# Cross-partition reduction and broadcast of the adaLN modulation rows moved from PE/ACT/DVE matmuls to Pool accumulate-DMAs

A Trainium2 kernel in raw Bass, reviewed for correctness before it was run.

## The reference

~~~python
import jax, jax.numpy as jnp
from jax import lax
import numpy as np
D_MODEL = 1024
BATCH = 1
SEQ = 512
DEPTH = 1
CHUNK = 64
CONV_W = D_MODEL
CONV_A_K = 3
LRU_W = D_MODEL
LRU_HEADS = 8
LRU_BW = LRU_W // LRU_HEADS
CONV_B_K = 4
LRU_C = 8.0
D_FF = 4 * D_MODEL
N_MOD = 6
N_IN = 3 * CONV_W + 2 * LRU_W + 2 * D_MODEL
EPS = 1e-6
SPLITS = (CONV_W, 2 * CONV_W, 3 * CONV_W, 3 * CONV_W + LRU_W,
          3 * CONV_W + 2 * LRU_W, 3 * CONV_W + 2 * LRU_W + D_MODEL)
kernel_name = "hybrid_shortconv_rglru_sandwich_adaln"
def rms_norm(x, g):
    xf = x.astype(jnp.float32)
    y = xf * lax.rsqrt(jnp.mean(xf * xf, axis=-1, keepdims=True) + EPS)
    return (y * g.astype(jnp.float32)).astype(x.dtype)
def causal_dwconv(x, w, b):
    k_w = w.shape[0]
    s = x.shape[1]
    xp = jnp.pad(x, ((0, 0), (k_w - 1, 0), (0, 0)))
    y = b
    for k in range(k_w):
        y = y + xp[:, k:k + s, :] * w[k]
    return y
def block_diag_linear(x, w, b):
    bsz, s, _ = x.shape
    xh = x.reshape(bsz, s, LRU_HEADS, LRU_BW)
    y = jnp.einsum("bshi,hij->bshj", xh, w).reshape(bsz, s, LRU_W)
    return y + b
def _lin_combine(left, right):
    a1, b1 = left
    a2, b2 = right
    return a1 * a2, a2 * b1 + b2
def chunked_linear_scan(a, b):
    bsz, s, w = a.shape
    n = s // CHUNK
    a_c = a.reshape(bsz, n, CHUNK, w)
    b_c = b.reshape(bsz, n, CHUNK, w)
    a_cum, h_loc = lax.associative_scan(_lin_combine, (a_c, b_c), axis=2)
    def step(h_prev, inp):
        a_k, h_k = inp
        h_full = h_k + a_k * h_prev[:, None, :]
        return h_full[:, -1, :], h_full
    h0 = jnp.zeros((bsz, w), a.dtype)
    _, hs = lax.scan(step, h0, (jnp.swapaxes(a_cum, 0, 1), jnp.swapaxes(h_loc, 0, 1)))
    return jnp.swapaxes(hs, 0, 1).reshape(bsz, s, w)
def rg_lru(x, w_r, b_r, w_i, b_i, lam):
    xf = x.astype(jnp.float32)
    r = jax.nn.sigmoid(block_diag_linear(xf, w_r.astype(jnp.float32), b_r.astype(jnp.float32)))
    i = jax.nn.sigmoid(block_diag_linear(xf, w_i.astype(jnp.float32), b_i.astype(jnp.float32)))
    log_a = -LRU_C * r * jax.nn.softplus(-lam.astype(jnp.float32))
    a = jnp.exp(log_a)
    mult = jnp.sqrt(-jnp.expm1(2.0 * log_a))
    h = chunked_linear_scan(a, mult * (i * xf))
    return h.astype(x.dtype)
def hybrid_mixer(h, w_in, conv_a_w, conv_a_b, w_a_out, conv_b_w, conv_b_b,
                 w_gate_r, b_gate_r, w_gate_i, b_gate_i, lru_lambda, w_b_out, w_o):
    proj = h @ w_in
    b_a, c_a, v_a, x_b, g_b, u_a, u_b = jnp.split(proj, SPLITS, axis=-1)
    y_a = b_a * causal_dwconv(c_a * v_a, conv_a_w, conv_a_b)
    x_b = causal_dwconv(x_b, conv_b_w, conv_b_b)
    y_b = rg_lru(x_b, w_gate_r, b_gate_r, w_gate_i, b_gate_i, lru_lambda) * jax.nn.gelu(g_b)
    m = jax.nn.sigmoid(u_a) * (y_a @ w_a_out) + jax.nn.sigmoid(u_b) * (y_b @ w_b_out)
    return m @ w_o
def sq_relu_mlp(h, w_up, w_down):
    return jnp.square(jax.nn.relu(h @ w_up)) @ w_down
def setup_inputs(seed: int = 0) -> dict:
    key = jax.random.key(seed)
    ks = jax.random.split(key, 24)
    L, D = DEPTH, D_MODEL
    f32 = jnp.float32
    def nrm(k, shape, scale):
        return jax.random.normal(k, shape, f32) * scale
    u = jax.random.uniform(ks[15], (L, LRU_W), f32, 0.9, 0.999)
    return {
        "x": nrm(ks[0], (BATCH, SEQ, D), 1.0),
        "c": nrm(ks[1], (BATCH, D), 1.0),
        "w_mod": nrm(ks[2], (L, D, N_MOD * D), 0.5 * D ** -0.5),
        "b_mod": nrm(ks[3], (L, N_MOD * D), 0.02),
        "g_pre_mix": 1.0 + nrm(ks[4], (L, D), 0.02),
        "g_post_mix": 1.0 + nrm(ks[5], (L, D), 0.02),
        "w_in": nrm(ks[6], (L, D, N_IN), D ** -0.5),
        "conv_a_w": nrm(ks[7], (L, CONV_A_K, CONV_W), CONV_A_K ** -0.5),
        "conv_a_b": nrm(ks[8], (L, CONV_W), 0.02),
        "w_a_out": nrm(ks[9], (L, CONV_W, D), CONV_W ** -0.5),
        "conv_b_w": nrm(ks[10], (L, CONV_B_K, LRU_W), CONV_B_K ** -0.5),
        "conv_b_b": nrm(ks[11], (L, LRU_W), 0.02),
        "w_gate_r": nrm(ks[12], (L, LRU_HEADS, LRU_BW, LRU_BW), LRU_BW ** -0.5),
        "b_gate_r": nrm(ks[13], (L, LRU_W), 0.02),
        "w_gate_i": nrm(ks[14], (L, LRU_HEADS, LRU_BW, LRU_BW), LRU_BW ** -0.5),
        "b_gate_i": nrm(ks[16], (L, LRU_W), 0.02),
        "lru_lambda": jnp.log(u) - jnp.log1p(-u),
        "w_b_out": nrm(ks[17], (L, LRU_W, D), LRU_W ** -0.5),
        "w_o": nrm(ks[18], (L, D, D), D ** -0.5),
        "g_pre_mlp": 1.0 + nrm(ks[19], (L, D), 0.02),
        "g_post_mlp": 1.0 + nrm(ks[20], (L, D), 0.02),
        "w_mlp_up": nrm(ks[21], (L, D, D_FF), D ** -0.5),
        "w_mlp_down": nrm(ks[22], (L, D_FF, D), D_FF ** -0.5),
    }
def reference(x, c, w_mod, b_mod, g_pre_mix, g_post_mix, w_in, conv_a_w, conv_a_b,
              w_a_out, conv_b_w, conv_b_b, w_gate_r, b_gate_r, w_gate_i, b_gate_i,
              lru_lambda, w_b_out, w_o, g_pre_mlp, g_post_mlp, w_mlp_up, w_mlp_down):
    c_act = jax.nn.silu(c)
    for l in range(DEPTH):
        mod = (c_act @ w_mod[l] + b_mod[l])[:, None, :]
        sh_m, sc_m, gt_m, sh_f, sc_f, gt_f = jnp.split(mod, N_MOD, axis=-1)
        h = rms_norm(x, g_pre_mix[l]) * (1.0 + sc_m) + sh_m
        y = hybrid_mixer(h, w_in[l], conv_a_w[l], conv_a_b[l], w_a_out[l],
                         conv_b_w[l], conv_b_b[l], w_gate_r[l], b_gate_r[l],
                         w_gate_i[l], b_gate_i[l], lru_lambda[l], w_b_out[l], w_o[l])
        x = x + gt_m * rms_norm(y, g_post_mix[l])
        h = rms_norm(x, g_pre_mlp[l]) * (1.0 + sc_f) + sh_f
        y = sq_relu_mlp(h, w_mlp_up[l], w_mlp_down[l])
        x = x + gt_f * rms_norm(y, g_post_mlp[l])
    return x
_drawn_inputs = setup_inputs
def setup_inputs(seed=0):
    import zlib
    import numpy as np
    out = dict(_drawn_inputs(seed))
    spreads = {}
    factors = {'g_pre_mix': 5.911,
     'g_post_mix': 8.0,
     'conv_a_b': 64.0,
     'conv_b_b': 64.0,
     'b_gate_r': 200.0,
     'b_gate_i': 200.0,
     'g_pre_mlp': 28.139,
     'g_post_mlp': 104.964}
    for name, (base, spread) in spreads.items():
        noise = np.random.default_rng([zlib.crc32(name.encode()), seed]).standard_normal(out[name].shape)
        drawn = base * np.exp(spread * noise) if base else spread * noise
        out[name] = __import__('jax').numpy.asarray(drawn.astype(out[name].dtype))
    for name, factor in factors.items():
        out[name] = (out[name] * factor).astype(out[name].dtype)
    return out
~~~

## The kernel before

This version passed the check below.

Parts that the change does not touch are left out, as marked.

~~~python
import concourse.bass as bass
from concourse import mybir
from contextlib import ExitStack
def hybrid_layer_kernel(nc, x, c, w_mod, b_mod, g_pre_mix, g_post_mix, w_in, conv_a_w, conv_a_b,
                        w_a_out, conv_b_w, conv_b_b, w_gate_r, b_gate_r, w_gate_i, b_gate_i,
                        lru_lambda, w_b_out, w_o, g_pre_mlp, g_post_mlp, w_mlp_up, w_mlp_down, out):
    f32 = mybir.dt.float32
    f32r = mybir.dt.float32r
    ALU = mybir.AluOpType
    ACT = mybir.ActivationFunctionType
    AX = mybir.AxisListType
    ds = bass.ds
    P = 128
    SEQ, D = x.shape[1], x.shape[2]
    NB = D // P
    TB = SEQ // P
    FB = w_mlp_up.shape[2] // P
    HALF = D // 2
    KA, KB = conv_a_w.shape[1], conv_b_w.shape[1]
    EPS = 1e-6
    LRU_C = 8.0
    RING = 4
    GROUPS = ((0, 1), (2, 3), (4, 5), (6, 7))
    PE_ROWS = 4
    N_FIRST, W0_RING = 6, 4
    U_GATE, U_BOUT, U_WO, U_UP = 4 * NB, 8 * NB, 9 * NB, 10 * NB
    NCONV = RING
    NPAIR = (FB - NCONV) // 2
    U_DOWN = U_UP + NCONV
    QUAD, TOK = NB // 2 * P, SEQ // 2
    PRODUCTS, SPLITS = 7, 4
    KHALF = FB // 2
    GROUP = 4
    DGROUPS = KHALF // GROUP
    CHUNKS = 2 * DGROUPS
    w_in_v = w_in[0].rearrange("(k p) n -> p k n", p=P)
    w_a_v = w_a_out[0].rearrange("(k p) n -> p k n", p=P)
    w_b_v = w_b_out[0].rearrange("(k p) n -> p k n", p=P)
    w_o_v = w_o[0].rearrange("(k p) n -> p k n", p=P)
    w_up_v = w_mlp_up[0].rearrange("(k p) n -> p k n", p=P)
    w_dn_v = w_mlp_down[0].rearrange("(k p) n -> p k n", p=P)
    w_mod_v = w_mod[0].rearrange("(k p) n -> p k n", p=P)
    w_sums = nc.dram_tensor("w_dn_sums", (4, CHUNKS, P, 2, HALF), f32, kind="Internal").ap()
    x_v = x[0].rearrange("(t p) d -> p t d", p=P)
    out_v = out[0].rearrange("(t p) d -> p t d", p=P)
    COL_B, COL_C, COL_V, COL_XB, COL_G, COL_UA, COL_UB = [j * D for j in range(7)]
    ctx = ExitStack()
    with ctx:
        def sem(name):
            return ctx.enter_context(nc.semaphore(name))
        def sb(name, shape, dt=f32):
            return ctx.enter_context(nc.sbuf_tensor(name, shape, dt))
# ... lines 53 to 66 left out
        KIB = 1024
        ROW = SEQ * 4
# ... lines 69 to 72 left out
        arena = ctx.enter_context(nc.sbuf_tensor("arena", [P, arena_bytes // 4], f32))
        O_XS, O_HT, O_YA, O_YB, O_RING, O_RAW, O_HM, O_MB, O_MR, O_GS = [
# ... lines 75 to 92 left out
        w_hi = at("w_hi", [P, RING, D], O_RING, f32r)
        w_lo = at("w_lo", [P, RING, D], O_RING + 16 * KIB, f32r)
        raw = at("raw", [P, RING, D], O_RAW)
        xnt = at("xnt", [P, NB, SEQ], O_HM)
        hm = at("hm", [P, NB, SEQ], O_HM)
        modb = at("modb", [P, 4 * D], O_MB)
        modb_lo = at("modb_lo", [P, 4 * D], O_MB, f32r)
        modb_hi = at("modb_hi", [P, HALF], O_XS + (NB - 1) * ROW, f32r)
        modb_hi_last = at("modb_hi_last", [P, HALF], O_HT, f32r)
        modraw = at("modraw", [P, 2, 2, HALF], O_MR)
        g_bc = at("g_bc", [P, 2, D], O_MR)
        gel = at("gel", [P, SEQ], O_GS)
        sig_a = at("sig_a", [P, SEQ], O_GS + ROW)
        picked = at("picked", [P, HALF // P, P], O_GS)[:, :, :]
        M0_BUFS = 14
# ... lines 108 to 160 left out
        ps = ctx.enter_context(nc.psum_tensor("ps", [P, 8, HALF], f32))
        B_R, B_I, B_T0, B_T1 = 4, 5, 6, 7
        C_GX, C_BS, C_BC, NEARLY = 0, NB, 2 * NB, 3 * NB
        C_GM, C_AB, C_BB, C_BR, C_BI, C_LAM, C_AW = [NEARLY + i * NB for i in range(7)]
        C_BW = C_AW + KA * NB
        NCOL = C_BW + KB * NB
# ... lines 167 to 271 left out
        yb_hi_ready = sem("yb_hi_ready")
        yb_lo_ready = sem("yb_lo_ready")
        siga_ready = sem("siga_ready")
        m_part = sem("m_part")
        sigb_ready = sem("sigb_ready")
        mod_acc = sem("mod_acc")
        mod_hi_ready = sem("mod_hi_ready")
        mod_lo_ready = sem("mod_lo_ready")
        mod_sum = sem("mod_sum")
        mod_copied = sem("mod_copied")
        diag_step = sem("diag_step")
        colf_ready = sem("colf_ready")
        gm_ready = sem("gm_ready")
        bout_scaled = sem("bout_scaled")
        m_f32 = sem("m_f32")
        m_hi_ready = sem("m_hi_ready")
# ... lines 288 to 335 left out
        SP_STEPS = 16
        WO_ORDER = [0, 1, 2, RING, 3, RING + 1, RING + 2, RING + 3]
        WO_FRONT, WO_BACK = {RING: 0, RING + 1: 2, RING + 2: 3, RING + 3: RING + 2}, {RING: 1, RING + 1: RING, RING + 2: RING + 1}
# ... lines 339 to 344 left out
        FIRST_BANK = ((0, 1, 2, 7), (3, 4, 5, 6))
        FIRST_DONE = ((1, 2, 3, 7), (4, 5, 6, 8))
        X_BANKS = 6
        X_LATE = {6: 4, 7: 5}
        FIRST_UNITS = ((0, 4, 0), (1, 0, 0), (2, 2, 0), (0, 5, 1), (1, 1, 1), (2, 3, 1))
        def bank(n, j):
            return FIRST_BANK[n][j] if isinstance(n, int) else j
        def done(n, j):
            return FIRST_DONE[n][j] if isinstance(n, int) else 4 * n + j + 1
        def gate_banks(n):
# ... lines 355 to 359 left out
        def wait(eng, semaphore, count):
            if not isinstance(count, int) or count > 0:
                eng.wait_ge(semaphore, count)
        def mm3(dst, l_hi, l_lo, r_hi, r_lo, first, last, chained=False):
            nc.tensor.matmul(dst, l_hi, r_hi, start=first, stop=False, skip_group_check=chained)
            nc.tensor.matmul(dst, l_hi, r_lo, start=False, stop=False, skip_group_check=chained)
# ... lines 366 to 374 left out
        D_BANK = (DR1, DR3, DR2, DR1, DR1, DR2, DR1)
        D_END = DGROUPS * D_A22
        Z_ORDER = (2, 3, 0, 1)
        SUMS = (D_S1, D_S2, D_S3, D_S4)
        RAW_SLOTS = RING + CHUNKS
        RAW_Y = (2, 6, 0, 4, 1, 5, 3, 7)
# ... lines 381 to 388 left out
            k = KHALF * upper + 2 * c
            return w_dn_v[:, k:k + 2, right * HALF:(right + 1) * HALF]
        DOWN_PART = {D_A11: (0, 0), D_A12: (1, 0), D_A22: (1, 1)}
        def chunk_rows(i):
            p, c = divmod(i, CHUNKS)
            return w_sums[SUMS.index(p), c] if p in SUMS else w_dn_part(*DOWN_PART[p], c)
        def sums_count(n):
            return 32 * n
        def sum_pieces():
            first = {D_S1: (0, 1), D_S3: (0, 0)}
            added = {D_S1: (1, 1), D_S2: (0, 0), D_S4: (1, 0), D_S3: (0, 1)}
            before = {D_S2: D_S1, D_S4: D_S2}
            for p in SUMS:
# ... lines 402 to 407 left out
        HD_PART = {D_A11: (0, 0), D_A12: (1, 0), D_S1: (0, 0), D_S2: (0, 0), D_S3: (0, 1), D_A22: (0, 0), D_S4: (1, 1)}
        HSUM_ORDER = (D_S1, D_S3, D_S2, D_A22)
# ... lines 410 to 420 left out
        SUMMED_WITH = {D_S3: D_S1, D_A12: D_A11, D_S4: D_S2}
# ... lines 422 to 560 left out
        def _(pool):
            nc.gpsimd.memset(ident[:, :], 0.0).then_inc(const_ready, 1)
            pool.wait_ge(const_ready, 1)
            nc.gpsimd.affine_select(out=ident[:, :], in_=ident[:, :], compare_op=ALU.not_equal, fill=1.0,
                                    base=0, pattern=[[-1, P]], channel_multiplier=1).then_inc(const_ready, 1)
            nc.gpsimd.memset(ones[:, :], 1.0).then_inc(const_ready, 1)
            nc.gpsimd.memset(eps_t[:, :], EPS).then_inc(const_ready, 1)
            def first_units_lo(k):
                pool.wait_ge(w0_hi_ready, k + 1)
                nc.gpsimd.tensor_tensor(w0_lo[:, k % W0_RING, :], raw0[:, k, :],
                                        w0_hi[:, k % W0_RING, :].bitcast(f32), ALU.subtract).then_inc(w0_lo_ready, 1)
            def input_lo(k):
                pool.wait_ge(h_hi, k + 1)
                nc.gpsimd.tensor_tensor(ht_lo[:, k, :], xnt[:, k, :], ht_hi[:, k, :].bitcast(f32), ALU.subtract).then_inc(h_lo, 1)
            first_units_lo(0)
            pool.wait_ge(h_lo, 1)
            input_lo(1)
            first_units_lo(1)
            for g in range(1, len(GROUPS)):
# ... lines 580 to 583 left out
                first_units_lo(k1)
            pool.wait_ge(mod0_sum, len(GROUPS))
            nc.gpsimd.memset(xbp[:, 0:KB - 1], 0.0).then_inc(const_ready, 1)
            nc.gpsimd.memset(cvp[:, 0:KA - 1], 0.0).then_inc(const_ready, 1)
            pieces = list(sum_pieces())
            def sum_piece(n):
                dst, start, more = pieces[n]
                wait(pool, sums_in, sums_count(n))
                pool.dma_start(dst, start).then_inc(sums_in, 16)
                pool.wait_ge(sums_in, sums_count(n) + 16)
                pool.dma_start(dst, more, accum_op=ALU.add).then_inc(sums_in, 16)
            for i in range(4):
                pool.wait_ge(unit_done, 4 * NB // 2 + 4 * i)
                nc.gpsimd.memset(modb[:, i * D:(i + 1) * D], 0.0).then_inc(zeromb_ready, 1)
            pool.wait_ge(zeromb_ready, 4)
            pool.dma_start(modb[0:1, :], b_mod[0:1, 2 * D:6 * D]).then_inc(pool_in0, 16)
            for n in range(len(pieces)):
                sum_piece(n)
        @block.scalar
        def _(act):
            A = nc.scalar.activation
            def split_hi(u, slot, u_free=None):
                if u_free is None:
                    u_free = 0 if isinstance(u, int) and u < N_FIRST + RING else u - RING + 1
                wait(act, unit_done, u_free)
                act.wait_ge(raw_in[slot], raw_count(u))
                A(w_hi[:, slot, :], raw[:, slot, :], ACT.Copy).then_inc(w_hi_ready, 1)
            act.dma_start(crows[:, :], c[0].rearrange("(b p) -> b p", p=P)).then_inc(c_in, 16)
            load_vectors(act, early, erows, 0, early_in)
            act.wait_ge(const_ready, 4)
            A(ysum[:, 3 * TB - 1:3 * TB], eps_t[:, 0:1], ACT.Sigmoid)
            act.wait_ge(c_sum, 1)
            A(c_act[:, :], ps[:, B_T0, 0:NB], ACT.Sigmoid).then_inc(sig_c, 1)
            A(ysum[:, 3 * TB - 2:3 * TB - 1], eps_t[:, 0:1], ACT.Sqrt)
            for t in range(TB):
# ... lines 619 to 623 left out
            def first_units_hi(k):
                if k >= W0_RING:
                    act.wait_ge(kblock_done, k - W0_RING + 1)
                act.wait_ge(raw0_in[k], 16)
                A(w0_hi[:, k % W0_RING, :], raw0[:, k, :], ACT.Copy).then_inc(w0_hi_ready, 1)
            def modulate(k, g):
                act.wait_ge(col0_ready, col0_count(g))
                A(xnt[:, k, :], ps[:, k, :] if g == 0 else xnt[:, k, :], ACT.Identity, scale=s_mix[:, k:k + 1],
                  bias=mcol[:, k:k + 1]).then_inc(h_f32, 1)
                act.wait_ge(h_f32, k + 1)
                A(ht_hi[:, k, :], xnt[:, k, :], ACT.Copy).then_inc(h_hi, 1)
            act.wait_ge(x_tr, X_BANKS)
            for k in (4, 5, 2):
                A(xnt[:, k, :], ps[:, k, :], ACT.Copy).then_inc(xnt_ready, 1)
            first_units_hi(0)
            for k in GROUPS[0]:
                modulate(k, 0)
            act.wait_ge(x_tr, NB)
            for k, late in X_LATE.items():
                A(xnt[:, k, :], ps[:, late, :], ACT.Copy).then_inc(xnt_ready, 1)
            first_units_hi(1)
            act.wait_ge(xnt_ready, 5)
# ... lines 646 to 672 left out
            def recurrence_root(n):
                act.wait_ge(q2_ready, n + 1)
                A(q_t[:, :], q_t[:, :], ACT.Sqrt).then_inc(mult_ready, 1)
            def mix(n, after_xb, splits, ahead_of_ya=lambda: None):
                xb_bank = bank(n, 0)
                act.wait_ge(unit_done, done(n, 0))
                wait(act, xc_conv, 3 * n)
                A(xbp[:, KB - 1:], ps[:, xb_bank, :], ACT.Copy).then_inc(xb_copied, 1)
                wait(act, ix_ready, n)
                A(xc[:, :], ps[:, xb_bank, :], ACT.Identity, scale=cols[:, ds(C_BW + (KB - 1) * NB + n, 1)],
                  bias=cols[:, ds(C_BB + n, 1)]).then_inc(xc_tap, 1)
                first = isinstance(n, int)
                if first:
                    act.wait_ge(unit_done, done(n, 1))
                    wait(act, cv_ready, n)
                    A(c_sb[:, :], ps[:, bank(n, 1), :], ACT.Copy).then_inc(c_copied, 1)
                if splits[0] is not None:
                    split_hi(splits[0], splits[0] % RING)
                after_xb()
                wait(act, gates_done, n)
                act.wait_ge(xc_conv, 3 * (n + 1))
                A(xc_hi[:, :], xc[:, :], ACT.Copy).then_inc(xc_hi_ready, 1)
                split_gates(n)
                if not first:
                    act.wait_ge(unit_done, 4 * n + 2)
                    wait(act, cv_ready, n)
                    A(c_sb[:, :], ps[:, 1, :], ACT.Copy).then_inc(c_copied, 1)
                if splits[1] is not None:
                    split_hi(splits[1], splits[1] % RING if isinstance(n, int) else 1)
                act.wait_ge(cv_ready, n + 1)
                wait(act, ya_lo_ready, n)
                A(ca[:, :], cvp[:, KA - 1:], ACT.Identity, scale=cols[:, ds(C_AW + (KA - 1) * NB + n, 1)],
# ... lines 705 to 707 left out
                ahead_of_ya()
                act.wait_ge(ya_f32, n + 1)
                A(ya_hi[:, ds(n, 1), :], ca[:, None, :], ACT.Copy).then_inc(ya_hi_ready, 1)
                if splits[3] is not None:
                    split_hi(splits[3], splits[3] % RING if isinstance(n, int) else 3)
# ... lines 713 to 715 left out
            mix(1, lambda: recurrence_root(0), (None, 11, None, None))
            with act.Fori(2, NB) as n:
                split_hi(4 * n + RING, 0)
                recurrence(n - 1)
                mix(n, lambda: recurrence_root(n - 1), (None,) + tuple(4 * n + RING + j for j in range(1, RING)))
            recurrence(NB - 1)
            def mod_hi(n, hi):
                A(hi[:, :], modb[:, ds(n * HALF, HALF)], ACT.Copy).then_inc(mod_hi_ready, 1)
            def mod_columns(n):
                A(modb[:, ds(n * HALF, HALF)], ps[:, B_T0, :], ACT.Copy).then_inc(mod_copied, 1)
            def gate(n):
                later = not isinstance(n, int)
                act.wait_ge(unit_done, U_GATE + 4 * n + 1)
                wait(act, yb_lo_ready, n)
                A(gel[:, :], ps[:, 0, :], ACT.Gelu_apprx_tanh).then_inc(gelu_ready, 1)
                if later:
                    act.wait_ge(mod_acc, 8 * n)
                split_hi(U_GATE + 4 * n + 4, 0)
                if later:
                    mod_hi(n - 1, modb_hi)
                act.wait_ge(unit_done, U_GATE + 4 * n + 2)
                wait(act, m_part, n)
                A(sig_a[:, :], ps[:, 1, :], ACT.Sigmoid).then_inc(siga_ready, 1)
                split_hi(U_GATE + 4 * n + 5, 1)
                act.wait_ge(yb_f32, n + 1)
                A(yb_hi[:, ds(n, 1), :], gel[:, None, :], ACT.Copy).then_inc(yb_hi_ready, 1)
                split_hi(U_GATE + 4 * n + 6, 2)
                act.wait_ge(unit_done, U_GATE + 4 * n + 4)
                A(sig_b[:, ds(n, 1), :], ps[:, 3:4, :], ACT.Sigmoid).then_inc(sigb_ready, 1)
                if later:
                    act.wait_ge(mod_sum, n)
                split_hi(U_GATE + 4 * n + 7, 3)
                if later:
                    mod_columns(n - 1)
            recurrence_root(NB - 1)
            act.wait_ge(scan_ready, NB)
            gate(0)
            with act.Fori(1, NB) as n:
                gate(n)
            act.wait_ge(mod_acc, 8 * NB)
            mod_hi(NB - 1, modb_hi_last)
            act.wait_ge(mod_sum, NB)
            mod_columns(NB - 1)
            def w_o_hi(k):
                j = k % RING
                if k >= RING:
                    act.wait_ge(unit_done, U_BOUT + k + 1)
                act.wait_ge(raw_in[j], raw_count(U_WO + k))
                A((wo2_hi if k < RING else w_hi)[:, j, :], raw[:, j, :], ACT.Copy).then_inc(w_hi_ready, 1)
            for n in range(NB):
                if n in WO_FRONT:
                    w_o_hi(WO_FRONT[n])
                act.wait_ge(m_f32, n + 1)
                A(m_hi[:, n, :], hm[:, n, :], ACT.Copy).then_inc(m_hi_ready, 1)
                if n < RING:
                    split_hi(U_BOUT + n + RING, n)
# ... lines 772 to 791 left out
            for t in range(TB):
# ... lines 793 to 806 left out
                if t == 2:
                    act.wait_ge(gm_ready, 2)
                act.wait_ge(xn2_tr, t + 1)
                for k in range(NB // 2):
# ... lines 811 to 974 left out
        def _(dve):
            V = nc.vector
# ... lines 977 to 1075 left out
            def recurrence_scan(n):
# ... lines 1077 to 1080 left out
                V.tensor_tensor_scan(hm[:, ds(n, 1), :].rearrange("p a n -> p (a n)"), a_t[:, :], i_t[:, :], 0.0, ALU.mult, ALU.add).then_inc(scan_ready, 1)
            def mix(n, after_conv, splits, ahead_of_ya=lambda: None):
                first = isinstance(n, int)
                if first:
                    dve.wait_ge(unit_done, done(n, 2))
                    dve.wait_ge(c_copied, n + 1)
                    wait(dve, ca_conv, 2 * n)
                    V.tensor_tensor(cvp[:, KA - 1:], c_sb[:, :], ps[:, bank(n, 2), :], ALU.mult).then_inc(cv_ready, 1)
                dve.wait_ge(xc_tap, n + 1)
                for k in range(KB - 1):
                    wait(dve, xc_conv, 3 * n + k)
                    V.scalar_tensor_tensor(xc[:, :], xbp[:, k:k + SEQ], cols[:, ds(C_BW + k * NB + n, 1)], xc[:, :],
                                           ALU.mult, ALU.add).then_inc(xc_conv, 1)
                after_conv()
                dve.wait_ge(xc_hi_ready, n + 1)
                wait(dve, gates_done, n)
                V.tensor_tensor(xc_lo[:, :], xc[:, :], f(xc_hi[:, :]), ALU.subtract).then_inc(xc_lo_ready, 1)
                dve.wait_ge(g_hi_ready, n + 1)
                V.tensor_tensor(g_lo[:, :, :], graw[:, :, :], f(g_hi[:, :, :]), ALU.subtract).then_inc(g_lo_ready, 1)
                if not first:
                    dve.wait_ge(unit_done, 4 * n + 3)
                    dve.wait_ge(c_copied, n + 1)
                    wait(dve, ca_tap, n)
                    V.tensor_tensor(cvp[:, KA - 1:], c_sb[:, :], ps[:, 2, :], ALU.mult).then_inc(cv_ready, 1)
                if splits[0] is not None:
                    split_lo(splits[0], splits[0] % RING)
# ... lines 1107 to 1109 left out
                for k in range(KA - 1):
                    wait(dve, ca_conv, 2 * n + k)
                    V.scalar_tensor_tensor(ca[:, :], cvp[:, k:k + SEQ], cols[:, ds(C_AW + k * NB + n, 1)], ca[:, :],
                                           ALU.mult, ALU.add).then_inc(ca_conv, 1)
                if splits[2] is not None:
                    split_lo(splits[2], splits[2] % RING if isinstance(n, int) else 2)
                dve.wait_ge(unit_done, done(n, 3))
                dve.wait_ge(ca_conv, 2 * (n + 1))
                V.tensor_tensor(ca[:, :], ca[:, :], ps[:, bank(n, 3), :], ALU.mult).then_inc(ya_f32, 1)
                ahead_of_ya()
                dve.wait_ge(ya_hi_ready, n + 1)
                V.tensor_tensor(ya_lo[:, ds(n, 1), :], ca[:, None, :], f(ya_hi[:, ds(n, 1), :]), ALU.subtract).then_inc(ya_lo_ready, 1)
                if splits[3] is not None:
                    split_lo(splits[3], splits[3] % RING if isinstance(n, int) else 3)
# ... lines 1124 to 1126 left out
                split_lo(4 * n + RING, 0)
                recurrence_gates(n - 1)
                mix(n, lambda: recurrence_scan(n - 1), (None,) + tuple(4 * n + RING + j for j in range(1, RING)))
            recurrence_gates(NB - 1)
            recurrence_scan(NB - 1)
            dve.wait_ge(pool_in0, 16)
            def mod_lo(n, hi):
                dve.wait_ge(mod_hi_ready, n + 1)
                V.tensor_tensor(modb_lo[:, ds(n * HALF, HALF)], modb[:, ds(n * HALF, HALF)], f(hi[:, :]),
                                ALU.subtract).then_inc(mod_lo_ready, 1)
            def gate(n, after_g):
                def mod_chunk(j):
                    dve.wait_ge(modraw_in[j % 2], 16 * (2 * n + j // 2 + 1))
                    for a in range(2):
                        wait(dve, mod_acc, 8 * n + 2 * j + a)
                        V.scalar_tensor_tensor(modb[:, ds(n * HALF, HALF)], modraw[:, j % 2, a, :],
                                               c_act[:, 2 * j + a:2 * j + a + 1], modb[:, ds(n * HALF, HALF)],
                                               ALU.mult, ALU.add).then_inc(mod_acc, 1)
                mod_chunk(0)
                dve.wait_ge(gelu_ready, n + 1)
                dve.wait_ge(scan_ready, n + 1)
                V.tensor_tensor(gel[:, None, :], gel[:, None, :], hm[:, ds(n, 1), :], ALU.mult).then_inc(yb_f32, 1)
                split_lo(U_GATE + 4 * n + 4, 0)
                after_g()
                mod_chunk(1)
                split_lo(U_GATE + 4 * n + 5, 1)
                dve.wait_ge(yb_hi_ready, n + 1)
                V.tensor_tensor(yb_lo[:, ds(n, 1), :], gel[:, None, :], f(yb_hi[:, ds(n, 1), :]), ALU.subtract).then_inc(yb_lo_ready, 1)
                mod_chunk(2)
                dve.wait_ge(unit_done, U_GATE + 4 * n + 3)
                dve.wait_ge(siga_ready, n + 1)
                V.tensor_tensor(hm[:, ds(n, 1), :], sig_a[:, None, :], ps[:, 2:3, :], ALU.mult).then_inc(m_part, 1)
                split_lo(U_GATE + 4 * n + 6, 2)
                mod_chunk(3)
                split_lo(U_GATE + 4 * n + 7, 3)
            gate(0, lambda: None)
            with dve.Fori(1, NB) as n:
                gate(n, lambda: mod_lo(n - 1, modb_hi))
            mod_lo(NB - 1, modb_hi_last)
            def w_o_lo(k):
                j = k % RING
                dve.wait_ge(w_hi_ready, wo_count(k))
                hi, lo = (wo2_hi, wo2_lo) if k < RING else (w_hi, w_lo)
                V.tensor_tensor(lo[:, j, :], raw[:, j, :], f(hi[:, j, :]), ALU.subtract).then_inc(w_lo_ready, 1)
            for n in range(NB):
                dve.wait_ge(unit_done, U_BOUT + n + 1)
                dve.wait_ge(sigb_ready, n + 1)
                V.tensor_tensor(sig_b[:, n, :], sig_b[:, n, :], ps[:, n % RING, :], ALU.mult).then_inc(bout_scaled, 1)
                if n < RING:
                    dve.wait_ge(mod_copied, 6)
                    diagonal_product(modb[:, D + n * HALF:D + (n + 1) * HALF], n)
                else:
                    w_o_lo(WO_FRONT[n])
                dve.wait_ge(bout_scaled, n + 1)
                V.tensor_tensor(hm[:, n, :], hm[:, n, :], sig_b[:, n, :], ALU.add).then_inc(m_f32, 1)
                if n < RING:
                    diagonal_sum(mcol[:, NB + 4 * n:NB + 4 * n + 4], n)
                elif n == RING:
                    dve.wait_ge(gbc_in, 32)
                    dve.wait_ge(mod_copied, 8)
                    V.tensor_tensor(modb[:, 0:D], modb[:, 0:D], g_bc[:, 0, :], ALU.mult).then_inc(gm_ready, 1)
                    dve.wait_ge(diag_step, 2 * RING)
                    V.scalar_tensor_tensor(s_mlp[:, :], mcol[:, 2 * NB:3 * NB], 1.0, cols[:, C_GM:C_GM + NB],
                                           ALU.add, ALU.mult).then_inc(colf_ready, 1)
                dve.wait_ge(m_hi_ready, n + 1)
                V.tensor_tensor(m_lo[:, n, :], hm[:, n, :], f(m_hi[:, n, :]), ALU.subtract).then_inc(m_lo_ready, 1)
                if n < RING:
                    split_lo(U_BOUT + n + RING, n)
                if n in WO_BACK:
                    w_o_lo(WO_BACK[n])
            def sum_13(n, b):
                dve.wait_ge(up_raw_in[b], 64 * (n // 2 + 1) if isinstance(n, int) else 32 * (n - b + 2))
                V.tensor_tensor(sums13(n), up_raw[:, b, 1:3, :],
                                up_raw[:, b, 0:1, :].to_broadcast([P, 2, QUAD]), ALU.add).then_inc(sums_ready, 1)
            def sum_2(n, b):
                dve.wait_ge(sums_ready, 3 * n + 1)
                V.tensor_tensor(sums21(n)[:, 0, :], sums21(n)[:, 1, :], up_raw[:, b, 2, :], ALU.add).then_inc(sums_ready, 1)
            def sum_4(n, b):
                dve.wait_ge(sums_ready, 3 * n + 2)
                V.tensor_tensor(sums34(n)[:, 1, :], sums21(n)[:, 0, :], up_raw[:, b, 3, :], ALU.add).then_inc(sums_ready, 1)
            w_o_lo(NB - 1)
            dve.wait_ge(gm_ready, 1)
            V.tensor_tensor(modb[:, 3 * D:4 * D], modb[:, 3 * D:4 * D], g_bc[:, 1, :], ALU.mult).then_inc(gm_ready, 1)
            dve.wait_ge(m_lo_ready, NB)
            for t in range(TB):
                for h in range(2):
                    dve.wait_ge(y_sq, 3 * t + 2 * h + 1)
                    V.tensor_tensor(y1[:, h * HALF:(h + 1) * HALF], ps[:, 2 * (t % 2) + h, :],
                                    modb[:, h * HALF:(h + 1) * HALF], ALU.mult).then_inc(y_gained, 1)
                dve.wait_ge(y_sqrt, t + 1)
                V.reciprocal(stat[:, 14:15], stat[:, 12:13]).then_inc(y_rstd, 1)
                dve.wait_ge(y_rstd, t + 1)
                dve.wait_ge(y_gained, 2 * t + 2)
                dve.wait_ge(xr_in[t], 32)
                V.scalar_tensor_tensor(xs[:, t, :], y1[:, :], stat[:, 14:15], xs[:, t, :], ALU.mult, ALU.add).then_inc(x1_ready, 1)
                if t == TB - 2:
                    split_lo(U_UP, 0)
# ... lines 1224 to 1238 left out
                for k in range(NB // 2, NB):
                    V.tensor_scalar(h2f[t // 2][:, k, cs], ps[:, B_I + 2 * (t % 2), (k - NB // 2) * P:(k - NB // 2 + 1) * P],
                                    s_mlp[:, k:k + 1], mcol[:, NB + k:NB + k + 1], ALU.mult, ALU.add).then_inc(h2_f32_dve, 1)
                if t == TB - 1:
                    sum_4(0, 0)
                for part in range(2):
                    dve.wait_ge(h2_hi_ready, 2 * t + part + 1)
                    ks = slice(part * NB // 2, (part + 1) * NB // 2)
                    V.tensor_tensor(h2_lo[:, t // 2, ks, cs], h2f[t // 2][:, ks, cs], f(h2_hi[:, t // 2, ks, cs]),
                                    ALU.subtract).then_inc(h2_lo_ready, 1)
            b11, b21, b12, b22 = [h2f[half][:, part * NB // 2:(part + 1) * NB // 2, :].rearrange("p k n -> p (k n)")
                                  for half in range(2) for part in range(2)]
            def tx_split_lo(i, count):
                dve.wait_ge(tx_hi_ready, count)
                V.tensor_tensor(tx_lo[i][:, :, :].rearrange("p k n -> p (k n)"), tx[:, i, :],
                                f(tx_hi[i][:, :, :]).rearrange("p k n -> p (k n)"), ALU.subtract).then_inc(tx_lo_ready, 1)
            def op_lo_a1(n, b):
                dve.wait_ge(wop_hi_ready, SPLITS * n + 1)
                V.tensor_tensor(wop_lo[:, OP_A11:OP_A12 + 1, :], up_raw[:, b, 2:4, :], f(wop_hi[:, OP_A11:OP_A12 + 1, :]),
                                ALU.subtract).then_inc(wop_lo_ready, 1)
            def op_lo_s21(n):
                dve.wait_ge(wop_hi_ready, SPLITS * n + 2)
                V.tensor_tensor(wop_lo[:, OP_S2:OP_S1 + 1, :], sums21(n), f(wop_hi[:, OP_S2:OP_S1 + 1, :]),
                                ALU.subtract).then_inc(wop_lo_ready, 1)
            def op_lo_s34(n):
                dve.wait_ge(wop_hi_ready, SPLITS * n + 3)
# ... lines 1265 to 1389 left out
        def _(pe):
# ... lines 1391 to 1449 left out
            COLUMNS_AT = {(1, 1): 1, (3, 1): 2, (5, 1): 3}
            for k in range(NB):
# ... lines 1452 to 1467 left out
                if k < W0_RING:
                    last.then_inc(kblock_done, 1)
            pe.wait_ge(col0_ready, col0_count(len(GROUPS) - 1))
            column_unit(N_FIRST, 2, ht_hi, ht_lo, bank(0, 3))
            def gates(n):
                pe.wait_ge(xc_lo_ready, n + 1)
                pe.wait_ge(g_lo_ready, n + 1)
                bank_r, bank_i = gate_banks(n)
                if isinstance(n, int) and n < 2:
                    pe.wait_ge(c_copied, n + 1)
                    pe.wait_ge(cv_ready, n + 1)
                else:
                    pe.wait_ge(r_ready, n)
                mm3(ps[:, bank_r, :], g_hi[:, 0, :], g_lo[:, 0, :], xc_hi[:, :], xc_lo[:, :], True, True)
                if not isinstance(n, int) or n >= 2:
                    pe.wait_ge(i_ready, n)
                mm3(ps[:, bank_i, :], g_hi[:, 1, :], g_lo[:, 1, :], xc_hi[:, :], xc_lo[:, :], True, True).then_inc(gates_done, 1)
            def mix(n):
                pe.wait_ge(xc_tap, n)
                column_unit(4 * n, 0, ht_hi, ht_lo, 0)
                gates(n - 1)
                pe.wait_ge(c_copied, n)
                column_unit(4 * n + 1, 1, ht_hi, ht_lo, 1)
                pe.wait_ge(cv_ready, n)
                column_unit(4 * n + 2, 2, ht_hi, ht_lo, 2)
                pe.wait_ge(ya_f32, n)
                column_unit(4 * n + 3, 3, ht_hi, ht_lo, 3)
            gates(0)
            column_unit(N_FIRST + 1, 3, ht_hi, ht_lo, bank(1, 3))
            pe.wait_ge(xc_tap, 1)
            column_unit(8, 0, ht_hi, ht_lo, 0)
            pe.wait_ge(r_ready, 1)
            column_unit(9, 1, ht_hi, ht_lo, 1)
            gates(1)
            pe.wait_ge(i_ready, 1)
            column_unit(10, 2, ht_hi, ht_lo, 2)
            pe.wait_ge(xc_tap, 2)
            column_unit(11, 3, ht_hi, ht_lo, 3)
            with pe.Fori(3, NB) as n:
                mix(n)
            def gate(n, bank_sems, before, after_g, after_a):
                u = U_GATE + 4 * n
                pe.wait_ge(bank_sems[0], n + before)
                column_unit(u, 0, ht_hi, ht_lo, 0)
                after_g()
                pe.wait_ge(bank_sems[1], n + before)
                column_unit(u + 1, 1, ht_hi, ht_lo, 1)
                pe.wait_ge(bank_sems[2], n + before)
                pe.wait_ge(ya_lo_ready, NB)
                column_unit(u + 2, 2, ya_hi, ya_lo, 2)
                after_a()
                pe.wait_ge(bank_sems[3], n + before)
                column_unit(u + 3, 3, ht_hi, ht_lo, 3)
            def mod_columns(n, hi):
                pe.wait_ge(mod_lo_ready, n + 1)
                wait(pe, mod_copied, n)
                nc.tensor.matmul(ps[:, B_T0, :], ones[:, :].bitcast(f32r), hi[:, :], start=True, stop=False)
                nc.tensor.matmul(ps[:, B_T0, :], ones[:, :].bitcast(f32r), modb_lo[:, ds(n * HALF, HALF)], start=False, stop=True).then_inc(mod_sum, 1)
            gate(0, (xc_tap, c_copied, cv_ready, ya_f32), NB, lambda: gates(NB - 1), lambda: None)
            with pe.Fori(1, NB) as n:
                gate(n, (gelu_ready, siga_ready, m_part, sigb_ready), 0, lambda: None, lambda: mod_columns(n - 1, modb_hi))
            pe.wait_ge(yb_lo_ready, NB)
            for j, bank_sem in enumerate((gelu_ready, siga_ready, m_part, sigb_ready)):
                pe.wait_ge(bank_sem, NB)
                column_unit(U_BOUT + j, j, yb_hi, yb_lo, j)
                if j == 0:
                    mod_columns(NB - 1, modb_hi_last)
            with pe.Fori(1, NB // RING) as q:
                for j in range(RING):
                    pe.wait_ge(bout_scaled, RING * (q - 1) + j + 1)
                    column_unit(U_BOUT + RING * q + j, j, yb_hi, yb_lo, j)
            TR_AFTER = 5
            def transposes(t):
# ... lines 1541 to 1548 left out
            for t in range(TB):
# ... lines 1550 to 1567 left out
                if t < TB - 1:
                    last.then_inc(y_done, 1)
            def up_first(j, half, halfway=lambda: None):
                pe.wait_ge(w_lo_ready, split_count(U_UP + j))
                for k in range(NB):
                    if k % (NB // 2) == 0:
                        pe.wait_ge(h2_lo_ready, 4 * half + 3 + k // (NB // 2))
                    last = mm3(ps[:, j, half * TOK:(half + 1) * TOK], w_hi[:, j, k * P:(k + 1) * P],
                               w_lo[:, j, k * P:(k + 1) * P], h2_hi[:, half, k, :], h2_lo[:, half, k, :],
# ... lines 1577 to 1639 left out
            DOWN_AFTER = {D_S2: (d_copied, copied_count(D_A11, 0)), D_S3: (d_copied, copied_count(D_S2, 0)),
# ... lines 1641 to 1662 left out
_INS = ['x', 'c', 'w_mod', 'b_mod', 'g_pre_mix', 'g_post_mix', 'w_in', 'conv_a_w', 'conv_a_b',
        'w_a_out', 'conv_b_w', 'conv_b_b', 'w_gate_r', 'b_gate_r', 'w_gate_i', 'b_gate_i',
        'lru_lambda', 'w_b_out', 'w_o', 'g_pre_mlp', 'g_post_mlp', 'w_mlp_up', 'w_mlp_down']
_OUTS = [((1, 512, 1024), 'float32')]
def kernel(**inputs):
# ... lines 1668 to 1673 left out
    for name in _INS:
        a = _np.ascontiguousarray(inputs[name])
        arrays[f"in_{name}_dram"] = a
        args.append(nc.dram_tensor(f"in_{name}_dram", a.shape, _mybir.dt.from_np(a.dtype), kind="ExternalInput").ap())
    for i, (shape, dtype) in enumerate(_OUTS):
        dt = _mybir.dt.from_np(_np.dtype(dtype))
        args.append(nc.dram_tensor(f"out_{i}_dram", shape, dt, kind="ExternalOutput").ap())
# ... lines 1681 to 1684 left out
~~~

## The change

The change takes the modulation vector's partition sum off the compute engines. The hi/lo split, the ones-matmul and the PSUM copy-back are replaced by a seven-step halving tree of accumulating DMAs on `modb`, a bounce of row 0 through the DRAM tensor `mod_row`, and a broadcast load to all partitions. The work is done in two column parts, so the first three vectors are available before `gt_f` is finished. DVE consumers move later (`DIAGONALS`, the `t == 1` gain product) so the DMA latency is hidden.

~~~diff
--- before.py
+++ after.py
@@ -40,8 +40,9 @@
     w_up_v = w_mlp_up[0].rearrange("(k p) n -> p k n", p=P)
     w_dn_v = w_mlp_down[0].rearrange("(k p) n -> p k n", p=P)
     w_mod_v = w_mod[0].rearrange("(k p) n -> p k n", p=P)
     w_sums = nc.dram_tensor("w_dn_sums", (4, CHUNKS, P, 2, HALF), f32, kind="Internal").ap()
+    mod_row = nc.dram_tensor("mod_row", (1, 4 * D), f32, kind="Internal").ap()
     x_v = x[0].rearrange("(t p) d -> p t d", p=P)
     out_v = out[0].rearrange("(t p) d -> p t d", p=P)
     COL_B, COL_C, COL_V, COL_XB, COL_G, COL_UA, COL_UB = [j * D for j in range(7)]
     ctx = ExitStack()
@@ -95,11 +96,8 @@
         raw = at("raw", [P, RING, D], O_RAW)
         xnt = at("xnt", [P, NB, SEQ], O_HM)
         hm = at("hm", [P, NB, SEQ], O_HM)
         modb = at("modb", [P, 4 * D], O_MB)
-        modb_lo = at("modb_lo", [P, 4 * D], O_MB, f32r)
-        modb_hi = at("modb_hi", [P, HALF], O_XS + (NB - 1) * ROW, f32r)
-        modb_hi_last = at("modb_hi_last", [P, HALF], O_HT, f32r)
         modraw = at("modraw", [P, 2, 2, HALF], O_MR)
         g_bc = at("g_bc", [P, 2, D], O_MR)
         gel = at("gel", [P, SEQ], O_GS)
         sig_a = at("sig_a", [P, SEQ], O_GS + ROW)
@@ -274,12 +272,8 @@
         siga_ready = sem("siga_ready")
         m_part = sem("m_part")
         sigb_ready = sem("sigb_ready")
         mod_acc = sem("mod_acc")
-        mod_hi_ready = sem("mod_hi_ready")
-        mod_lo_ready = sem("mod_lo_ready")
-        mod_sum = sem("mod_sum")
-        mod_copied = sem("mod_copied")
         diag_step = sem("diag_step")
         colf_ready = sem("colf_ready")
         gm_ready = sem("gm_ready")
         bout_scaled = sem("bout_scaled")
@@ -391,8 +385,12 @@
         DOWN_PART = {D_A11: (0, 0), D_A12: (1, 0), D_A22: (1, 1)}
         def chunk_rows(i):
             p, c = divmod(i, CHUNKS)
             return w_sums[SUMS.index(p), c] if p in SUMS else w_dn_part(*DOWN_PART[p], c)
+        TREE = (P // 2, P // 4, P // 8, P // 16, P // 32, P // 64, P // 128)
+        MOD_PARTS = ((0, 3 * D, 6), (3 * D, 4 * D, NB))
+        def mod_count(i):
+            return 16 * (1 + (i + 1) * (len(TREE) + 2))
         def sums_count(n):
             return 32 * n
         def sum_pieces():
             first = {D_S1: (0, 1), D_S3: (0, 0)}
@@ -596,9 +594,26 @@
                 pool.wait_ge(unit_done, 4 * NB // 2 + 4 * i)
                 nc.gpsimd.memset(modb[:, i * D:(i + 1) * D], 0.0).then_inc(zeromb_ready, 1)
             pool.wait_ge(zeromb_ready, 4)
             pool.dma_start(modb[0:1, :], b_mod[0:1, 2 * D:6 * D]).then_inc(pool_in0, 16)
-            for n in range(len(pieces)):
+            def mod_rows(i):
+                first, end, blocks = MOD_PARTS[i]
+                cs = slice(first, end)
+                pool.wait_ge(mod_acc, 8 * blocks)
+                done = 16 * (1 + i * (len(TREE) + 2))
+                for half in TREE:
+                    pool.dma_start(modb[0:half, cs], modb[half:2 * half, cs], accum_op=ALU.add,
+                                   max_dma_last_dim=4 * D).then_inc(pool_in0, 16)
+                    done += 16
+                    pool.wait_ge(pool_in0, done)
+                pool.dma_start(mod_row[0:1, cs], modb[0:1, cs]).then_inc(pool_in0, 16)
+                pool.wait_ge(pool_in0, done + 16)
+                pool.dma_start(modb[:, cs], mod_row[0:1, cs].to_broadcast([P, end - first])).then_inc(pool_in0, 16)
+            MOD_AT = 11
+            for n in range(0, len(pieces)):
+                if n == MOD_AT:
+                    mod_rows(0)
+                    mod_rows(1)
                 sum_piece(n)
         @block.scalar
         def _(act):
             A = nc.scalar.activation
@@ -718,22 +733,13 @@
                 split_hi(4 * n + RING, 0)
                 recurrence(n - 1)
                 mix(n, lambda: recurrence_root(n - 1), (None,) + tuple(4 * n + RING + j for j in range(1, RING)))
             recurrence(NB - 1)
-            def mod_hi(n, hi):
-                A(hi[:, :], modb[:, ds(n * HALF, HALF)], ACT.Copy).then_inc(mod_hi_ready, 1)
-            def mod_columns(n):
-                A(modb[:, ds(n * HALF, HALF)], ps[:, B_T0, :], ACT.Copy).then_inc(mod_copied, 1)
             def gate(n):
-                later = not isinstance(n, int)
                 act.wait_ge(unit_done, U_GATE + 4 * n + 1)
                 wait(act, yb_lo_ready, n)
                 A(gel[:, :], ps[:, 0, :], ACT.Gelu_apprx_tanh).then_inc(gelu_ready, 1)
-                if later:
-                    act.wait_ge(mod_acc, 8 * n)
                 split_hi(U_GATE + 4 * n + 4, 0)
-                if later:
-                    mod_hi(n - 1, modb_hi)
                 act.wait_ge(unit_done, U_GATE + 4 * n + 2)
                 wait(act, m_part, n)
                 A(sig_a[:, :], ps[:, 1, :], ACT.Sigmoid).then_inc(siga_ready, 1)
                 split_hi(U_GATE + 4 * n + 5, 1)
@@ -741,22 +747,14 @@
                 A(yb_hi[:, ds(n, 1), :], gel[:, None, :], ACT.Copy).then_inc(yb_hi_ready, 1)
                 split_hi(U_GATE + 4 * n + 6, 2)
                 act.wait_ge(unit_done, U_GATE + 4 * n + 4)
                 A(sig_b[:, ds(n, 1), :], ps[:, 3:4, :], ACT.Sigmoid).then_inc(sigb_ready, 1)
-                if later:
-                    act.wait_ge(mod_sum, n)
                 split_hi(U_GATE + 4 * n + 7, 3)
-                if later:
-                    mod_columns(n - 1)
             recurrence_root(NB - 1)
             act.wait_ge(scan_ready, NB)
             gate(0)
             with act.Fori(1, NB) as n:
                 gate(n)
-            act.wait_ge(mod_acc, 8 * NB)
-            mod_hi(NB - 1, modb_hi_last)
-            act.wait_ge(mod_sum, NB)
-            mod_columns(NB - 1)
             def w_o_hi(k):
                 j = k % RING
                 if k >= RING:
                     act.wait_ge(unit_done, U_BOUT + k + 1)
@@ -1129,13 +1127,9 @@
                 mix(n, lambda: recurrence_scan(n - 1), (None,) + tuple(4 * n + RING + j for j in range(1, RING)))
             recurrence_gates(NB - 1)
             recurrence_scan(NB - 1)
             dve.wait_ge(pool_in0, 16)
-            def mod_lo(n, hi):
-                dve.wait_ge(mod_hi_ready, n + 1)
-                V.tensor_tensor(modb_lo[:, ds(n * HALF, HALF)], modb[:, ds(n * HALF, HALF)], f(hi[:, :]),
-                                ALU.subtract).then_inc(mod_lo_ready, 1)
-            def gate(n, after_g):
+            def gate(n):
                 def mod_chunk(j):
                     dve.wait_ge(modraw_in[j % 2], 16 * (2 * n + j // 2 + 1))
                     for a in range(2):
                         wait(dve, mod_acc, 8 * n + 2 * j + a)
@@ -1146,9 +1140,8 @@
                 dve.wait_ge(gelu_ready, n + 1)
                 dve.wait_ge(scan_ready, n + 1)
                 V.tensor_tensor(gel[:, None, :], gel[:, None, :], hm[:, ds(n, 1), :], ALU.mult).then_inc(yb_f32, 1)
                 split_lo(U_GATE + 4 * n + 4, 0)
-                after_g()
                 mod_chunk(1)
                 split_lo(U_GATE + 4 * n + 5, 1)
                 dve.wait_ge(yb_hi_ready, n + 1)
                 V.tensor_tensor(yb_lo[:, ds(n, 1), :], gel[:, None, :], f(yb_hi[:, ds(n, 1), :]), ALU.subtract).then_inc(yb_lo_ready, 1)
@@ -1158,33 +1151,33 @@
                 V.tensor_tensor(hm[:, ds(n, 1), :], sig_a[:, None, :], ps[:, 2:3, :], ALU.mult).then_inc(m_part, 1)
                 split_lo(U_GATE + 4 * n + 6, 2)
                 mod_chunk(3)
                 split_lo(U_GATE + 4 * n + 7, 3)
-            gate(0, lambda: None)
+            gate(0)
             with dve.Fori(1, NB) as n:
-                gate(n, lambda: mod_lo(n - 1, modb_hi))
-            mod_lo(NB - 1, modb_hi_last)
+                gate(n)
             def w_o_lo(k):
                 j = k % RING
                 dve.wait_ge(w_hi_ready, wo_count(k))
                 hi, lo = (wo2_hi, wo2_lo) if k < RING else (w_hi, w_lo)
                 V.tensor_tensor(lo[:, j, :], raw[:, j, :], f(hi[:, j, :]), ALU.subtract).then_inc(w_lo_ready, 1)
+            DIAGONALS = range(2, 2 + RING)
             for n in range(NB):
                 dve.wait_ge(unit_done, U_BOUT + n + 1)
                 dve.wait_ge(sigb_ready, n + 1)
                 V.tensor_tensor(sig_b[:, n, :], sig_b[:, n, :], ps[:, n % RING, :], ALU.mult).then_inc(bout_scaled, 1)
-                if n < RING:
-                    dve.wait_ge(mod_copied, 6)
-                    diagonal_product(modb[:, D + n * HALF:D + (n + 1) * HALF], n)
-                else:
+                if n >= RING:
                     w_o_lo(WO_FRONT[n])
+                if n in DIAGONALS:
+                    i = n - DIAGONALS[0]
+                    dve.wait_ge(pool_in0, mod_count(0))
+                    diagonal_product(modb[:, D + i * HALF:D + (i + 1) * HALF], i)
                 dve.wait_ge(bout_scaled, n + 1)
                 V.tensor_tensor(hm[:, n, :], hm[:, n, :], sig_b[:, n, :], ALU.add).then_inc(m_f32, 1)
-                if n < RING:
-                    diagonal_sum(mcol[:, NB + 4 * n:NB + 4 * n + 4], n)
-                elif n == RING:
+                if n in DIAGONALS:
+                    diagonal_sum(mcol[:, NB + 4 * i:NB + 4 * i + 4], i)
+                elif n == DIAGONALS[-1] + 1:
                     dve.wait_ge(gbc_in, 32)
-                    dve.wait_ge(mod_copied, 8)
                     V.tensor_tensor(modb[:, 0:D], modb[:, 0:D], g_bc[:, 0, :], ALU.mult).then_inc(gm_ready, 1)
                     dve.wait_ge(diag_step, 2 * RING)
                     V.scalar_tensor_tensor(s_mlp[:, :], mcol[:, 2 * NB:3 * NB], 1.0, cols[:, C_GM:C_GM + NB],
                                            ALU.add, ALU.mult).then_inc(colf_ready, 1)
@@ -1205,11 +1198,13 @@
                 dve.wait_ge(sums_ready, 3 * n + 2)
                 V.tensor_tensor(sums34(n)[:, 1, :], sums21(n)[:, 0, :], up_raw[:, b, 3, :], ALU.add).then_inc(sums_ready, 1)
             w_o_lo(NB - 1)
             dve.wait_ge(gm_ready, 1)
-            V.tensor_tensor(modb[:, 3 * D:4 * D], modb[:, 3 * D:4 * D], g_bc[:, 1, :], ALU.mult).then_inc(gm_ready, 1)
             dve.wait_ge(m_lo_ready, NB)
             for t in range(TB):
+                if t == 1:
+                    dve.wait_ge(pool_in0, mod_count(1))
+                    V.tensor_tensor(modb[:, 3 * D:4 * D], modb[:, 3 * D:4 * D], g_bc[:, 1, :], ALU.mult).then_inc(gm_ready, 1)
                 for h in range(2):
                     dve.wait_ge(y_sq, 3 * t + 2 * h + 1)
                     V.tensor_tensor(y1[:, h * HALF:(h + 1) * HALF], ps[:, 2 * (t % 2) + h, :],
                                     modb[:, h * HALF:(h + 1) * HALF], ALU.mult).then_inc(y_gained, 1)
@@ -1504,9 +1499,9 @@
             pe.wait_ge(xc_tap, 2)
             column_unit(11, 3, ht_hi, ht_lo, 3)
             with pe.Fori(3, NB) as n:
                 mix(n)
-            def gate(n, bank_sems, before, after_g, after_a):
+            def gate(n, bank_sems, before, after_g):
                 u = U_GATE + 4 * n
                 pe.wait_ge(bank_sems[0], n + before)
                 column_unit(u, 0, ht_hi, ht_lo, 0)
                 after_g()
@@ -1514,25 +1509,17 @@
                 column_unit(u + 1, 1, ht_hi, ht_lo, 1)
                 pe.wait_ge(bank_sems[2], n + before)
                 pe.wait_ge(ya_lo_ready, NB)
                 column_unit(u + 2, 2, ya_hi, ya_lo, 2)
-                after_a()
                 pe.wait_ge(bank_sems[3], n + before)
                 column_unit(u + 3, 3, ht_hi, ht_lo, 3)
-            def mod_columns(n, hi):
-                pe.wait_ge(mod_lo_ready, n + 1)
-                wait(pe, mod_copied, n)
-                nc.tensor.matmul(ps[:, B_T0, :], ones[:, :].bitcast(f32r), hi[:, :], start=True, stop=False)
-                nc.tensor.matmul(ps[:, B_T0, :], ones[:, :].bitcast(f32r), modb_lo[:, ds(n * HALF, HALF)], start=False, stop=True).then_inc(mod_sum, 1)
-            gate(0, (xc_tap, c_copied, cv_ready, ya_f32), NB, lambda: gates(NB - 1), lambda: None)
+            gate(0, (xc_tap, c_copied, cv_ready, ya_f32), NB, lambda: gates(NB - 1))
             with pe.Fori(1, NB) as n:
-                gate(n, (gelu_ready, siga_ready, m_part, sigb_ready), 0, lambda: None, lambda: mod_columns(n - 1, modb_hi))
+                gate(n, (gelu_ready, siga_ready, m_part, sigb_ready), 0, lambda: None)
             pe.wait_ge(yb_lo_ready, NB)
             for j, bank_sem in enumerate((gelu_ready, siga_ready, m_part, sigb_ready)):
                 pe.wait_ge(bank_sem, NB)
                 column_unit(U_BOUT + j, j, yb_hi, yb_lo, j)
-                if j == 0:
-                    mod_columns(NB - 1, modb_hi_last)
             with pe.Fori(1, NB // RING) as q:
                 for j in range(RING):
                     pe.wait_ge(bout_scaled, RING * (q - 1) + j + 1)
                     column_unit(U_BOUT + RING * q + j, j, yb_hi, yb_lo, j)
~~~

## The check

The check is the build for the chip, then a run in the instruction-level simulator with its race detector on. The run must end, and the outputs must be finite and agree with the reference within bounds. The ways it can end:

A. it passes
B. a data race: two accesses to the same memory (SBUF, PSUM or DRAM) that nothing orders, a PSUM bank conflict among them
C. a semaphore race: a wait that different increments can meet, or an increment or clear that is not ordered with a wait and can change what the wait sees
D. deadlock or hang: instructions wait on each other for ever, whether the build finds the cycle, the simulator stops, or the run times out
E. NaN or inf turns up in an output or on the way
F. wrong values: finite, but they differ from the reference by more than the check allows
G. a read of memory that was never written or still holds another tile's data, or an access out of bounds
H. the build refuses the kernel: no space, an operand or instruction that the hardware rules do not allow, or a check of the builder such as low-precision accumulation
I. the chip stops the program with an error

## The review, before the run

**1. `pool_in0` counts: least trust.** One semaphore now carries every DMA of the sequence.
- The bias load gives 16.
- Part 0 adds seven tree steps (to 128), the row store (to 144) and the broadcast (to 160). `mod_count(0)` is 16·(1+9) = 160.
- Part 1 ends at 16·(1+18) = 304, which is `mod_count(1)`. The totals agree.

The order of increments is the doubtful part. Each tree step is followed by `pool.wait_ge(pool_in0, done)`, and the row store by `pool.wait_ge(pool_in0, done + 16)`. The broadcast, `pool.dma_start(modb[:, cs], mod_row[0:1, cs].to_broadcast(...))`, is followed by no wait.

`mod_rows(1)` then waits only for `mod_acc` at 64, which says nothing about the broadcast. It issues its first tree DMA on the same `pool_in0`, and only afterwards waits for 176. From 144, two DMAs of 16 can therefore be in flight together.

DVE waits `dve.wait_ge(pool_in0, mod_count(0))`, that is 160, at n = 2 of the B_OUT loop. That value can be reached as 144 + 16 from the broadcast, as 144 + 16 from part 1's tree step, or as a mixture. In the latter cases `diagonal_product(modb[:, D + i * HALF:...])` reads rows still being overwritten.

The Trainium skill's DMA page says that DMAs through the same engine are not ordered, and that two in flight on one semaphore can satisfy a wait early. Issuing both from Pool closes nothing. The columns of the two DMAs are disjoint, so they do not race with each other; the ambiguity lies in the wait.

Timing may usually let the broadcast land before `mod_acc` reaches 64, but no edge enforces it. `sum_piece`, by contrast, waits `sums_count(n)` before each new start. A wait for `done` at the head of `mod_rows(1)`, or a second semaphore, would close it. Part 0's first tree step is safe, since `mod_acc` at 48 implies DVE passed `pool_in0` at 16.

**2. Tree data.** The halves 64, 32, …, 1 each fold `modb[half:2*half]` into `modb[0:half]`, with disjoint partitions and a wait between steps. The bias exists only in row 0, so it is counted once. `mod_row` is written, waited for, then read. Safe.

**3. DVE to Pool.** 3·D is six HALF blocks and 8·6 = 48; all eight give 64. DVE's later writes lie in 3D:4D while part 0 is reduced. Safe.

**4. Deadlock.** Pool stops at piece 11 for `mod_acc`. The visible gate code needs nothing from later sum pieces. DVE finishes all gates before waiting for 160. The second `gm_ready` moves to DVE `t == 1`, and ACT waits for it at `t == 2`, so DVE's earlier step feeds ACT's later one. No cycle seen.

**5. Diagonals.** n = 2..5 maps to i = 0..3, which covers columns D..3D. `diag_step` reaches 8 before the `s_mlp` product at n = 6. `gt_m` is in part 0, so the product on `modb[:, 0:D]` is covered by the same 160 wait. `picked` shares the gel area and its last use now comes two blocks later. The visible users are DVE or finished; the left-out part is a small risk.

**6. Removed pieces.** No visible line still uses `mod_copied`, `mod_sum`, `modb_lo` or `modb_hi`. Bank `B_T0` loses users and gains none.

**7. Build.** The accumulating SBUF-to-SBUF DMA is on Pool, the queue that supports accumulation. Rows of 3072 fp32 under `max_dma_last_dim=4*D` are unusual and carry some risk of refusal.

**8. Numerics.** The sum is fp32 throughout and everything it reads is initialised by the memsets and the bias load. No concern.

Chances: A 25%, B 9%, C 53%, D 3%, E 1%, F 2%, G 1%, H 5%, I 1%.

Forecast: C.

## The result

The version failed with a semaphore race.

~~~text
SemaphoreRace: DVE (I-2563) waits for semaphore $137 pool_in0 >= 160, which can be met by Pool (I-806) (incremented it to 32), Pool (I-808) (incremented it to 48), Pool (I-810) (incremented it to 64), Pool (I-812) (incremented it to 80), Pool (I-814) (incremented it to 96), Pool (I-816) (incremented it to 112), Pool (I-818) (incremented it to 128), Pool (I-820) (incremented it to 144), Pool (I-822) (incremented it to 160) and also by Pool (I-806) (incremented it to 32), Pool (I-808) (incremented it to 48), Pool (I-810) (incremented it to 64), Pool (I-812) (incremented it to 80), Pool (I-814) (incremented it to 96), Pool (I-816) (incremented it to 112), Pool (I-818) (incremented it to 128), Pool (I-820) (incremented it to 144), Pool (I-822) (incremented it to 160), Pool (I-824) (incremented it to 176), Pool (I-826) (incremented it to 192), Pool (I-828) (incremented it to 208), Pool (I-830) (incremented it to 224), Pool (I-832) (incremented it to 240), Pool (I-834) (incremented it to 256), Pool (I-836) (incremented it to 272): on hardware the wait may pass after either.
~~~

## The repair

A later version passed the same check. Against the failing version:

~~~diff
--- before.py
+++ after.py
@@ -602,18 +602,19 @@
                 done = 16 * (1 + i * (len(TREE) + 2))
                 for half in TREE:
                     pool.dma_start(modb[0:half, cs], modb[half:2 * half, cs], accum_op=ALU.add,
                                    max_dma_last_dim=4 * D).then_inc(pool_in0, 16)
                     done += 16
                     pool.wait_ge(pool_in0, done)
                 pool.dma_start(mod_row[0:1, cs], modb[0:1, cs]).then_inc(pool_in0, 16)
                 pool.wait_ge(pool_in0, done + 16)
                 pool.dma_start(modb[:, cs], mod_row[0:1, cs].to_broadcast([P, end - first])).then_inc(pool_in0, 16)
+                pool.wait_ge(pool_in0, mod_count(i))
             MOD_AT = 11
             for n in range(0, len(pieces)):
                 if n == MOD_AT:
                     mod_rows(0)
                     mod_rows(1)
                 sum_piece(n)
         @block.scalar
         def _(act):
             A = nc.scalar.activation
~~~

## Why

**The fault.** `pool_in0` counts every DMA of `mod_rows`, and nothing separates the last DMA of part 0 from the first DMA of part 1. Part 0 ends with

`pool.dma_start(modb[:, cs], mod_row[0:1, cs].to_broadcast([P, end - first])).then_inc(pool_in0, 16)`

and no wait follows it. `mod_rows(1)` begins with `pool.wait_ge(mod_acc, 8 * blocks)`, which is 64 for `NB` = 8. DVE increments `mod_acc`, so that wait does not show that the broadcast has landed. Pool then issues the first accumulating DMA of part 1 on the same semaphore.

**The arithmetic.** Each DMA adds 16, so the message can be mapped by counting.
- The bias load brings the count to 16.
- I-806 to I-818 are the seven tree steps of part 0, reaching 32 to 128.
- I-820 is the row store, reaching 144.
- I-822 is the broadcast, reaching 160, which is `mod_count(0)`.
- I-824 to I-836 are the seven tree steps of part 1, reaching 176 to 272.

Every DMA up to I-820 is complete before I-822 starts, because Pool waits for each `done` and then for `done + 16`. From 144 on, I-822 and I-824 can both be in flight, with 32 increments between them. Any 16 of those satisfy `dve.wait_ge(pool_in0, mod_count(0))`. Unless all 16 are the broadcast's, DVE could then run `diagonal_product` on columns of `modb` that the broadcast is still filling.

The `mod_acc` wait does not keep the two apart. DVE makes its last `mod_acc` increment in the gate loop, before the B_OUT loop where it waits for 160. The 64 can therefore already be there when Pool reaches `mod_rows(1)`.

The later steps of part 1 do not add an ambiguity of their own. Once I-824 is issued, Pool waits for 176. Eleven DMAs have then been issued in all, so that value needs every one of them, the broadcast included.

**The repair.** The one added line, `pool.wait_ge(pool_in0, mod_count(i))`, removes the fault in its `i` = 0 instance. Pool cannot issue I-824 until the count is 160. The only increments that can take 144 to 160 are then the broadcast's own, so DVE's wait means what it was written to mean.

This is a cure and not a silencing. It adds the missing order on the machine, and the version with it passed. Part 1 still raises the semaphore past 160 without any order against DVE's wait, and the check accepts that: Pool issues those DMAs only after its own wait for 160, and the value only grows, so DVE's wait cannot miss it.

The `i` = 1 instance waits for 304. The code shown issues nothing on `pool_in0` after that, so this instance is not part of the cure. It only holds Pool before `sum_piece(11)`. A wait for `done` at the head of `mod_rows(1)`, or a second semaphore for part 1, should serve equally (not run).

**Not settled.** The B_OUT loop has four waits for 160, at n = 2 to 5, and the message does not say which one I-2563 is. The message also does not say why its second list stops at 272 rather than including the store (288) and broadcast (304) of part 1.

## On a chip

It could do harm on a chip: the Trainium skill's page "DMA: Bandwidth & Descriptors" says each of the 16 engines posts its own +1 for a DMA issued from Pool (SWDGE), and that a wait on a semaphore shared by two DMAs in flight was seen to pass while part of the earlier one was stale. Here a few fast engines could post for both the broadcast and the tree step, and DVE would form the `mcol` and `s_mlp` inputs from rows not yet overwritten. How often the timing would allow it is not shown.

## The review in hindsight

The review named the cause and chose the right letter. The deciding step was to notice that the broadcast "is followed by no wait", and then to ask what `mod_rows(1)` waits for before its first DMA: `mod_acc` at 64, "which says nothing about the broadcast". Counting from 144 gave two DMAs in flight against DVE's 160. The first remedy it offered, a wait for `done` at the head of `mod_rows(1)`, is the same order that the repair adds at the end of `mod_rows(0)`.

One detail is overstated: that 160 may be reached as "144 + 16 from part 1's tree step". The DMA page describes each engine's increment as a strongly ordered write, landing after every earlier write from that engine. If both DMAs use all 16 engines, the tree step's full 16 implies the broadcast's 16, and the count would be 176. The mixture, which the review also names, is the real case. Closing the hazard does not depend on the difference.

The remark that timing "may usually let the broadcast land before `mod_acc` reaches 64" was not derived from any line. Pool reaches this code only after eleven `sum_piece` calls, so `mod_acc` may already be 64.

## What to carry to other kernels

When a helper that chains DMAs on one semaphore is called twice, look at the seam between the calls: if another engine waits for the count at which the first call ends, the issuing engine must know, as by a wait, that the last DMA of that call has landed before it issues the next DMA on that semaphore. A wait on another semaphore at the seam does not count unless it shows that the last DMA has landed. Totals that agree with the waits are not enough; at each value another engine waits for, only one set of increments may be able to reach it. Where another engine waits for such a value, it serves to let the issuing engine wait for the exact count or to give each DMA in flight its own semaphore.
